# A change to a kernel

A Trainium2 kernel in raw Bass. Each change is traced through the code before it is run; then its result is given, and at the end why.

## The inputs

From the reference program:

~~~python
D_MODEL = 1024
BATCH = 1
SEQ = 1024
DEPTH = 1
N_Q_HEADS = 8
N_KV_HEADS = 2
HEAD_DIM = 64
WINDOW = 128
ATTN_BLOCK = WINDOW
ROPE_THETA = 10000.0
MLSTM_HEADS = 4
MLSTM_HEAD_DIM = 128
MLSTM_CHUNK = 64
CONV_WIDTH = 4
D_FF = -(-8 * D_MODEL // (3 * 256)) * 256
NORM_EPS = 1e-6
ATTN_Q_WIDTH = N_Q_HEADS * HEAD_DIM
ATTN_KV_WIDTH = N_KV_HEADS * HEAD_DIM
MLSTM_WIDTH = MLSTM_HEADS * MLSTM_HEAD_DIM
IN_SPLIT_SIZES = (ATTN_Q_WIDTH, ATTN_KV_WIDTH, ATTN_KV_WIDTH,
                  MLSTM_WIDTH, MLSTM_WIDTH, MLSTM_WIDTH, MLSTM_WIDTH,
                  MLSTM_HEADS, MLSTM_HEADS, D_MODEL, D_MODEL)
IN_WIDTH = sum(IN_SPLIT_SIZES)
RET_HEADS = 8
DSA_HEADS = 8
RET_WIDTH = RET_HEADS * HEAD_DIM
DSA_WIDTH = DSA_HEADS * HEAD_DIM
MIX_WIDTH = RET_WIDTH + DSA_WIDTH
IDX_HEADS = 8
IDX_DIM = 64
TOPK_MAX = 256
RET_CHUNK = 128
Q_BLOCK = 128
D_FF_2 = 2816
CONV_WIDTH_2 = 3
EPS = 1e-6
_drawn_inputs = setup_inputs
def setup_inputs(seed=0):
    out = dict(first_inputs(seed))
    for name, value in second_inputs(seed + 1).items():
        if name != "x":
            out[name + "_2"] = value
    return out
def setup_inputs(seed=0):
    import zlib
    import numpy as np
    out = dict(_drawn_inputs(seed))
    spreads = {}
    factors = {'conv_b': 8.0,
     'attn_sinks': 7.722,
     'mix_norm_post_2': 4.027,
     'ffn_norm_pre_2': 3.753,
     'ffn_norm_post_2': 5.511,
     'conv_b_2': 7.57}
    for name, (base, spread) in spreads.items():
        noise = np.random.default_rng([zlib.crc32(name.encode()), seed]).standard_normal(out[name].shape)
        drawn = base * np.exp(spread * noise) if base else spread * noise
        out[name] = __import__('jax').numpy.asarray(drawn.astype(out[name].dtype))
    for name, factor in factors.items():
        out[name] = (out[name] * factor).astype(out[name].dtype)
    return out
~~~

## The kernel

This version passes the check below. Parts that the changes do not touch are left out, as marked.

~~~python
import itertools
import numpy as np
from contextlib import ExitStack
import concourse.bass as bass
from concourse import mybir
F32 = mybir.dt.float32
R32 = mybir.dt.float32r
I32 = mybir.dt.int32
ALU = mybir.AluOpType
ACT = mybir.ActivationFunctionType
AX = mybir.AxisListType
P = 128
SEQ = 1024
D = 1024
TB = SEQ // P
KD = D // P
HALF = SEQ // 2
EPS = 1e-6
NEG = -1e30
QH, KVH, HD = 8, 2, 64
MH, MD = 4, 128
# ... lines 22 to 31 left out
class Chain:
    def __init__(self, eng, sem):
        self.eng, self.sem, self.base, self.k, self.i, self.per = eng, sem, 0, 0, None, 0
# ... lines 35 to 45 left out
        at = self.base + self.k
        self.eng.wait_ge(self.sem, at if self.i is None else self.i * self.per + at)
class Core:
    def __init__(self, nc, dram):
        self.nc, self.dram, self.n, self.sems, self.cursor = nc, dram, 0, [], 0
        self.base = -(-nc.sbuf_base // 64) * 64
    def sem(self, name):
        self.n += 1
        self.sems.append(self.nc.alloc_semaphore(name=f"{name}_{self.n}"))
        return self.sems[-1]
# ... lines 56 to 59 left out
    def lay(self, kb, name, shape, dt=F32):
        self.n += 1
        return self.nc.alloc_sbuf_tensor_at(f"sb_{name}_{self.n}", shape, dt, offset=self.base + int(kb * 1024))
    def sb(self, scope, name, shape, dt=F32):
        at = self.cursor
        size = int(np.prod(shape[1:])) * (2 if dt == mybir.dt.bfloat16 else 4)
        self.cursor += -(-size // 64) * 64
        scope.callback(setter, self, at)
        self.n += 1
        return self.nc.alloc_sbuf_tensor_at(f"sb_{name}_{self.n}", shape, dt, offset=self.base + at)
def setter(core, at):
    core.cursor = min(core.cursor, at)
class Pair:
    def __init__(self, hi, lo):
        self.hi, self.lo = hi, lo
    def __getitem__(self, i):
        return Pair(self.hi[i], self.lo[i])
class Halves:
    def __init__(self, core, kb, name):
        self.parts = [Pair(core.lay(kb + 32 * n, f"{name}_hi{n}", [P, KD, HALF], R32), core.lay(kb + 32 * n + 16, f"{name}_lo{n}", [P, KD, HALF], R32))
                      for n in range(2)]
    def half(self, k, hf):
        return self.parts[hf][:, k, :]
# ... lines 83 to 85 left out
    nc.tensor.matmul(out, stationary.hi, moving.hi, start=start, stop=False)
    nc.tensor.matmul(out, stationary.hi, moving.lo, start=False, stop=False)
    return nc.tensor.matmul(out, stationary.lo, moving.hi, start=False, stop=stop)
# ... lines 89 to 92 left out
def in_chunks(eng, round_, chain=None, per=0):
    with eng.Fori(0, TB - 1) as n:
        if chain:
            chain.start(n, per)
        round_(n, True)
# ... lines 98 to 157 stand in the diff
        self.core, self.wt, self.acc, self.modc, self.cst, self.col = core, wt, acc, modc, cst, col
        self.hf_gain, self.post = hf_gain, post
        self.got = [core.sem(f"late_got{u}") for u in range(4)]
        self.used, self.ready, self.summed = (core.sem(n) for n in ("late_used", "late_ready", "late_summed"))
        self.wv = core.dram["w_ada"].rearrange("a (k p) n -> p (a k) n", p=P)
    def load(self, sp, parts):
        for n in range(parts[0] * KD, (parts[1]) * KD):
            if n >= 4:
                sp.wait_ge(self.used, n - 3)
            sp.dma_start(self.wt[:, n % 4, :], self.wv[:, n % KD, (2 + n // KD) * D:(3 + n // KD) * D]).then_inc(self.got[n % 4], 16)
    def add_up(self, dve, chain, first, last):
        nc, wt, acc = self.core.nc, self.wt, self.acc
        for n in range(first, last):
            j, k = n // KD, n % KD
            dve.wait_ge(self.got[n % 4], (n // 4 + 1) * 16)
            if k == 0 and j >= 2:
                dve.wait_ge(self.summed, j - 1)
# ... lines 175 to 179 left out
            dve.sem_inc(self.used, 1)
            if k == KD - 1:
                dve.sem_inc(self.ready, 1)
    def sum_up(self, pe, part):
        pe.wait_ge(self.ready, part + 1)
# ... lines 185 to 187 left out
        last.then_inc(self.summed, 1)
    def finish(self, dve, chain):
        nc, modc, col = self.core.nc, self.modc, self.col
        dve.wait_ge(self.summed, self.PARTS)
        chain(nc.vector.tensor_tensor(modc[:, 2 * KD:6 * KD], self.core.ps[:, 7, 0:4 * KD], col("b_ada")[:, 2 * KD:6 * KD], ALU.add))
# ... lines 193 to 268 stand in the diff
        self.posf = core.sb(scope, "posf", [P, TB])
        self.ang = core.sb(scope, "ang", [P, TB, HD // 2])
        self.turns = core.sb(scope, "turns", [P, 2, TB, HD // 2])
        self.rest = core.sb(scope, "rest", [P, 2, TB, HD // 2])
        self.reduced, self.waves = core.sem("reduced"), core.sem("waves")
    def reduce(self, dve, chain):
# ... lines 275 to 278 left out
        for part in self.zeros:
# ... lines 280 to 294 left out
        dve.sem_inc(self.reduced, 1)
    def sines(self, act):
        act.wait_ge(self.reduced, 1)
        for half in range(2):
            part = slice(half * HD // 2, (half + 1) * HD // 2)
# ... lines 300 to 306 stand in the diff
        w = Pair(core.sb(scope, "w_hi", [P, KD, 512], R32), core.sb(scope, "w_lo", [P, KD, 512], R32))
        if cos is not None:
            m1 = core.sb(scope, "rope_cos", [P, 512])
            m2 = core.sb(scope, "rope_sin", [P, 512])
            rr = core.sb(scope, "rotated", [P, 2, 512])
        raw_got = [core.sem(f"raw_got{k}") for k in range(KD)]
        hi_done, split_done, k_used = core.sem("hi_done"), core.sem("split_done"), core.sem("k_used")
        gemm_done, dve_read, act_read = core.sem("gemm_done"), core.sem("dve_read"), core.sem("act_read")
        rr_ready, turned, turn_out, own = core.sem("rr_ready"), core.sem("turned"), core.sem("turn_out"), core.sem("own")
# ... lines 316 to 329 left out
            if t == TB - 1:
                eng.wait_ge(k_used, (c + 1) * KD)
            else:
                eng.wait_ge(gemm_done, c * (TB - 1) + t + 1)
# ... lines 334 to 349 stand in the diff
            def _(pe):
                def turn(n):
                    c, t = items[n]
                    m = turn_no[n]
                    if m is None:
                        return
                    pe.wait_ge(rr_ready, m + 1)
                    if m >= 2:
                        pe.wait_ge(turn_out, m - 1)
                    for j in range(chunks[c]["turned"]):
# ... lines 360 to 366 stand in the diff
                        if act_at[n - 4]:
                            pe.wait_ge(act_read, act_at[n - 4])
                    for k in range(KD):
                        if t == 0:
                            pe.wait_ge(split_done, c * KD + k + 1)
# ... lines 372 to 385 left out
            def _(dve):
                chain = Chain(dve, own)
                def split(c):
                    for k in range(KD):
# ... lines 390 to 396 stand in the diff
                    ropes = chunks[c].get("ropes")
                    if not ropes:
                        if late:
                            late.add_up(dve, chain, late_at[n], late_at[n + 1])
# ... lines 401 to 403 left out
                    for q, (at, heads, *_) in enumerate(ropes):
# ... lines 405 to 408 left out
                        lo = sin[:, t:t + 1, 0:HD // 2].to_broadcast([P, heads, HD // 2])
                        hi = sin[:, t:t + 1, HD // 2:HD].to_broadcast([P, heads, HD // 2])
                        nc.vector.tensor_tensor(a, src, co, ALU.mult).then_inc(own, 1)
                        nc.vector.tensor_tensor(b[:, :, 0:HD // 2], src[:, :, HD // 2:HD], lo, ALU.mult).then_inc(own, 1)
                        nc.vector.tensor_tensor(b[:, :, HD // 2:HD], src[:, :, 0:HD // 2], hi, ALU.mult).then_inc(own, 1)
                        chain.k += 3
                    dve.wait_ge(own, chain.k)
                    dve.sem_inc(dve_read, 1)
# ... lines 417 to 419 left out
                    for q, (at, heads, outs) in enumerate(ropes):
                        for head, to in outs(heads):
                            cs = slice(at + head * HD, at + head * HD + (heads * HD if len(outs(heads)) == 1 else HD))
                            o = slice(to, to + cs.stop - cs.start)
                            nc.vector.tensor_tensor(to_rows[:, o], m1[:, cs], m2[:, cs], ALU.add).then_inc(own, 1)
                            chain.k += 1
                    dve.wait_ge(own, chain.k)
                    if m is not None:
                        dve.sem_inc(rr_ready, 1)
# ... lines 429 to 433 left out
            def _(act):
                def split(c):
                    for k in range(KD):
                        act.wait_ge(raw_got[k], 16 * sum(len(ch["cols"]) for ch in chunks[:c + 1]))
                        if c:
                            act.wait_ge(k_used, (c - 1) * KD + k + 1)
                        nc.scalar.activation(w.hi[:, k, 0:width[c]], raw[:, k, 0:width[c]], ACT.Copy).then_inc(hi_done, 1)
                def out(n):
                    m = turn_no[n]
                    if m is None:
                        return
                    c, t = items[n]
                    act.wait_ge(turned, m + 1)
# ... lines 447 to 453 stand in the diff
                    for at, wide, dst, func, scale in chunks[c].get("copies", ()):
                        product(act, c, t)
                        if chunks[c].get("ropes"):
# ... lines 457 to 460 left out
                        nc.scalar.activation(to, src, func, scale=scale).then_inc(act_read, 1)
                    if n:
                        out(n - 1)
                out(len(items) - 1)
# ... lines 465 to 470 stand in the diff
    def __init__(self, core, places, if_rows, b_i, b_f, cst, lane, b, gcol, dec, v_ones):
        self.core, self.nc, self.cst, self.if_rows, self.b_i, self.b_f = core, core.nc, cst, if_rows, b_i, b_f
        self.lane, self.b, self.gcol, self.dec, self.v_ones = lane, b, gcol, dec, v_ones
# ... lines 474 to 477 left out
        (self.turned, self.abs_ready, self.exp_out, self.ln_done, self.rows_ready, self.exp_done, self.g_turned) = (core.sem(n) for n in (
            "gates_turned", "abs_ready", "gate_exp", "ln_done", "gate_rows_ready", "gate_exps", "g_turned"))
# ... lines 480 to 496 left out
    def rows(self, dve, chain):
        nc, chunk, each = self.nc, self.chunk, self.each
        lane, b, m, keep, mprev, last_less = self.lane, self.b, self.m, self.lane[0:MH], self.mprev, self.last_less
# ... lines 500 to 528 left out
        for q, at in enumerate(LANES):
# ... lines 530 to 545 left out
def window_phase(core, at, h, wv, qT, kT, v, sink, yaT, taps, conv_bias, qkT, soT, gates_of, cst):
    nc, lay = core.nc, core.lay
# ... lines 548 to 556 left out
    mx, neg, sd, es, den, part = (small[:, n] for n in range(6))
# ... lines 558 to 560 left out
     pv_done, o_read, ot_done, ya_out, own, passed) = (core.sem(n) for n in (
        "tile_done", "base_done", "taps_done", "silu_done", "o_done", "hi_done", "split_done", "s_done", "s_read", "neg_ready", "sunk", "exp_done",
        "t_done", "t_out_act", "t_out_dve", "pv_done", "o_read", "ot_done", "ya_out", "own", "passed"))
    ps = lambda j: core.ps[:, 2 * j:2 * j + 2, :].rearrange("p b n -> p (b n)")
    column = lambda m: OFF_MQK + m * P if m < n_qk else OFF_MO + (m - n_qk) * P if m < M else OFF_GA
    with nc.Block() as block:
        @block.sync
        def _(sp):
            for m in range(M + 1):
                if m >= 2:
                    sp.wait_ge(split_done, m - 1)
                sp.dma_start(raw[:, m % 2], wv[:, :, column(m):column(m) + P]).then_inc(w_got[m % 2], 16)
        @block.gpsimd
        def _(pool):
            for m in range(M + 1):
                pool.wait_ge(w_got[m % 2], 16 * (m // 2 + 1))
                if m >= 2:
                    pool.wait_ge(mm_done, 2 * m - 2)
                split_tile(nc, pool, passed, hi_done, m + 1, raw[:, m % 2], w[:, m % 2], split_done)
        @block.tensor
        def _(pe):
            def steps(s, first, last):
                m, hf = s // 2, s % 2
# ... lines 584 to 595 left out
            def scores(u):
# ... lines 597 to 599 left out
                for q in range(4):
                    pair, base = (4 * g + q) // 2, HD * (q % 2)
                    rows = slice(base, base + HD)
# ... lines 603 to 605 left out
            def turn(u):
                pe.wait_ge(exp_done, 5 * u + 5)
                if u:
                    pe.wait_ge(o_read, u)
                if u >= 2:
                    pe.wait_ge(ya_out, u // 2)
                for c in range(2):
                    for j in range(4):
                        last = nc.tensor.transpose(core.ps[:, 6 + c, j * P:(j + 1) * P], pr[:, u % 2, j, c * P:(c + 1) * P], cst["ident"])
                last.then_inc(t_done, 1)
# ... lines 616 to 627 left out
                    last = nc.tensor.transpose(core.ps[:, 7, j * P:(j + 1) * P], ob[:, 2 * j:2 * j + 2, :], cst["ident"])
# ... lines 629 to 759 left out
def recurrent_phase(core, at, h, wv, wba, wbm, qT, kT, v, R, gcol, dec, yaT, soT, w_norm, ya, ym, mT, spill, next_w, cst):
    nc, lay = core.nc, core.lay
# ... lines 762 to 777 left out
     ya_lo, ym_hi, ym_lo, own, passed) = (core.sem(n) for n in (
        "gate_done", "sig_done", "hi_done", "split_done", "wb_split", "br_done", "merged", "r_done", "s_done", "k_turned", "inter_done",
        "intra_done", "state_done", "w0_ready", "w_ready", "sw_ready", "kw_ready", "inter_out", "state_ready", "num_read", "h_ready",
        "centred", "squared", "sums", "rooted", "rows_ready", "h_turned", "y_out", "ya_hi", "ya_lo", "ym_hi", "ym_lo", "own", "passed"))
# ... lines 782 to 787 left out
    with nc.Block() as block:
# ... lines 789 to 826 left out
        def _(pool):
# ... lines 828 to 842 left out
                nc.gpsimd.tensor_tensor(var, var, cst["minus_half"][:, 0:MH], ALU.pow).then_inc(rooted, 1)
            gate_split(1)
            for st in range(STEPS):
# ... lines 846 to 848 left out
                T = at_step(st, 3, 2 * KD, KD + 1)
# ... lines 850 to 887 left out
                    last = nc.tensor.transpose(core.ps[:, 4, hd * MD:(hd + 1) * MD], kT[:, hd, n * L:(n + 1) * L], cst["ident"])
# ... lines 889 to 915 left out
                    last = nc.tensor.transpose(core.ps[:, 2, hd * MD:(hd + 1) * MD], v[:, n, hd, 0:MD], cst["ident"])
# ... lines 917 to 1057 left out
            def weights(n):
                act.wait_ge(w0_ready, n + 1)
                if n:
                    act.wait_ge(sw_ready, n)
                for hd in range(MH):
                    nc.scalar.activation(w1[:, hd], w0[:, hd], ACT.Exp, bias=gcol[:, n, 0, hd:hd + 1]).then_inc(w_ready, 1)
# ... lines 1064 to 1104 left out
class Up:
    CONV, UNITS = 2, 2
    def __init__(self, core, at, h, wg, wu, spill, late, next_w, conv=None):
        self.core, self.nc, self.h, self.sources, self.spill, self.late, self.conv = core, core.nc, h, (wg, wu), spill, late, conv
        base, more_at = at
        lay = core.lay
# ... lines 1111 to 1117 left out
        self.sums = [Pair(lay(base + a, f"h_sum_hi{n}", [P, 4, HALF], R32), lay(base + a + 8, f"h_sum_lo{n}", [P, 4, HALF], R32))
                     for n, a in enumerate((0, 32, 48))]
# ... lines 1120 to 1125 left out
        self.by_dve = 3 if conv else 5
# ... lines 1127 to 1134 left out
        (self.pair_sum, self.pair_hi, self.pair_lo, self.m_done, self.copied, self.part, self.gate_done, self.conv_base, self.conv_taps, self.pool_pair) = (
            core.sem(n) for n in ("pair_sums", "pair_hi_done", "pair_lo_done", "m_done", "copied", "part", "gate_done", "conv_base", "conv_taps", "pool_pair"))
# ... lines 1137 to 1182 left out
        def load(i, s):
            cols = bass.ds(i * (2 * P) + 2 * self.CONV * P, 2 * P)
            sp.dma_start(self.pairs_raw[:, s], self.sources[s][:, :, cols]).then_inc(self.pair_got[s], 16)
# ... lines 1186 to 1215 left out
        at = i * 14 + (7 * s + p + 1)
        pool.wait_ge(self.pair_hi, at)
        a, b, op = self.factors(s, p)
        src = a if op is None else self.tmp[:, (5 * s + p) % 2, :].rearrange("p (k c) -> p k c", c=P)
# ... lines 1220 to 1229 left out
        nc.gpsimd.tensor_scalar(self.units[:, 0], closing.cst["ident"], 1.0, 0.0, ALU.mult, ALU.add)
        nc.gpsimd.tensor_scalar(self.units[:, 1], closing.cst["ident"], -1.0, 0.0, ALU.mult, ALU.add).then_inc(self.units_made, 1)
# ... lines 1232 to 1246 left out
        nc, core, h = self.nc, self.core, self.h
        def first(n, hf, turned=()):
# ... lines 1249 to 1379 left out
                def free(j):
                    if s:
                        act.wait_ge(self.spilled[j], i * 16 + 16 * self.CONV)
                    else:
                        act.wait_ge(self.act_done, i * 2 + (2 * self.CONV - 1 + j))
# ... lines 1385 to 1446 left out
        chain = Chain(dve, self.own)
# ... lines 1448 to 1460 left out
        def old(i, j, before=lambda: None):
# ... lines 1462 to 1551 left out
    def __init__(self, core, at, tile, kt, wv, gain, mix, x_dram, out_dram, cst, h=None, h_gain=None, h_shift=None, late_banks=(5, 7, 1, 3), first=None, acts=None):
        self.core, self.nc, self.tile, self.kt, self.wv, self.gain, self.mix = core, core.nc, tile, kt, wv, gain, mix
        self.x_dram, self.out_dram, self.cst, self.h, self.h_gain, self.h_shift = x_dram, out_dram, cst, h, h_gain, h_shift
        lay = core.lay
# ... lines 1556 to 1561 left out
        self.junk = lay(at["small"], "junk", [P, D], mybir.dt.bfloat16)
        small = lay(at["small"] + 2, "sums", [P, 5 * TB])
        self.ssq = small[:, 0:2 * TB].rearrange("p (t c) -> p t c", c=2)
        self.rs, self.ms, self.rs2 = (small[:, n * TB:(n + 1) * TB] for n in (2, 3, 4))
# ... lines 1566 to 1570 left out
        self.x_got = [core.sem(f"x_got{t}") for t in range(TB)]
# ... lines 1572 to 1614 left out
        src, a, raw, w = self.parts(u)
# ... lines 1616 to 1630 left out
        src, a, raw, w = self.parts(u)
# ... lines 1632 to 1634 left out
        src, a, raw, w = self.parts(u)
# ... lines 1636 to 1650 left out
    def sp(self, sp, ahead=None):
# ... lines 1652 to 1690 left out
        stage = 0 if u < kt else 1 + (u - kt) // kt
# ... lines 1692 to 1709 left out
            last = nc.tensor.matmul(self.core.ps[:, 6 + k // 4, k % 4 * P:(k % 4 + 1) * P], self.cst["ones"],
                                    self.mix[:, 0, k * P:(k + 1) * P], start=True, stop=True)
# ... lines 1712 to 1722 left out
    def turn(self, pe, n):
        half, ring = (0, 2) if n < KD else (1, len(self.late_banks))
        if n % KD == 0:
            pe.wait_ge(self.y_ready, 4 * half + 4)
        if n % KD >= ring:
            pe.wait_ge(self.val_ready, n - ring + 1)
        for t in range(4):
            last = self.nc.tensor.transpose(self.core.ps[:, self.turn_bank(n), t * P:(t + 1) * P],
                                            self.mix[:, 4 * half + t, n % KD * P:(n % KD + 1) * P], self.cst["ident"])
        last.then_inc(self.turned, 1)
# ... lines 1733 to 1735 left out
        part = slice(c * HALF, (c + 1) * HALF)
# ... lines 1737 to 1754 left out
        part = self.h.half(n % KD, n // KD)
# ... lines 1756 to 1762 left out
            nc.vector.tensor_scalar(self.mix[:, 0, k * P:(k + 1) * P], self.cst["ident"], self.gain[:, k:k + 1], None,
                                    ALU.mult).then_inc(self.diag_ready, 1)
# ... lines 1765 to 1889 left out
        def _(sp):
            def ahead(u):
                if u in (1, 2, 4, 6):
                    up.load_first(sp, (1, 2, 4, 6).index(u))
            closing.sp(sp, ahead)
            closing.store(sp, 1)
            up.sp(sp)
        @block.tensor
        def _(pe):
            closing.pe(pe)
            up.pe(pe, closing)
        @block.vector
        def _(dve):
            closing.dve(dve)
            closing.dve_tail(dve)
            up.dve(dve)
        @block.scalar
        def _(act):
            closing.act(act)
            closing.act_tail(act)
            up.act(act)
        @block.gpsimd
        def _(pool):
            def ahead(u):
                if u in (1, 3, 5, 7):
                    up.split_first(pool, u // 2)
            pool.sem_inc(up.split_done, 2)
            closing.pool(pool, ahead)
            closing.pool_tail(pool)
            up.pool(pool, closing)
# ... lines 1920 to 1922 left out
        def _(sp):
            closing.sp(sp)
            closing.store(sp, 1)
            sp.wait_ge(closing.stored[0], 64)
            sp.wait_ge(closing.stored[1], 64)
        @block.tensor
        def _(pe):
            closing.pe(pe)
        @block.vector
        def _(dve):
            closing.dve(dve)
            dve.wait_ge(closing.x_done, TB)
        @block.scalar
        def _(act):
            closing.act(act)
        @block.gpsimd
        def _(pool):
            closing.pool(pool)
# ... lines 1941 to 2300 left out
SPAN = [(t + 1) * P for t in range(TB)]
AT = [sum(SPAN[:t]) for t in range(TB)]
# ... lines 2303 to 2310 left out
    def __init__(self, core, scope, bias, tops):
        self.core, self.nc, self.bias, self.tops = core, core.nc, bias, tops
        self.cand, self.later, self.fell = (core.sb(scope, n, [P, NP_], I32) for n in ("cand", "later", "fell"))
        self.sign, self.cnt, self.need = (core.sb(scope, n, [P, NP_]) for n in ("sign", "cnt", "need"))
        at = core.cursor
        self.masks = core.sb(scope, "masks", [P, sum(SPAN[t] for t in PICKED)], mybir.dt.bfloat16)
        self.eq, self.cum = (core.lay(at / 1024 + 4 * n, name, [P, SEQ]) for n, name in enumerate(("eq", "cum")))
        self.gt = core.sb(scope, "gt", [P, SEQ], mybir.dt.bfloat16)
        self.masked, self.counted, self.above, self.summed, self.chosen, self.joined, self.marked, self.signed, self.cut = (core.sem(n) for n in (
            "masked", "counted", "above", "summed", "chosen", "joined", "marked", "signed", "cut"))
# ... lines 2321 to 2413 left out
    def load(self, sp, r, spilled):
        if r >= 2:
            sp.wait_ge(self.o_done, r - 1)
        sp.wait_ge(spilled[r % 2], 16 * (r // 2 + 1))
        sp.dma_start(self.kr[:, r % 2, :], self.k_d[0, r * P:(r + 1) * P, :]).then_inc(self.kr_got[r % 2], 16)
        sp.wait_ge(spilled[r % 2], 16 * ((TB + r) // 2 + 1))
        sp.dma_start(self.vr[:, r % 2, :], self.v_d[0, r * P:(r + 1) * P, :]).then_inc(self.vr_got[r % 2], 16)
# ... lines 2421 to 2686 left out
                def weights(c, first, last):
                    for k in range(first, last):
                        n = c * KD + k
                        if n >= 4:
                            sp.wait_ge(lo_done, n - 3)
                        sp.dma_start(raw[:, n % 4, :], wv[:, k, starts[c]:starts[c] + W]).then_inc(raw_got[n % 4], 16)
# ... lines 2693 to 3072 left out
def block_kernel(nc, dram, out, const_names, ret_names):
    tile_of = lambda w: w.rearrange("a (k p) n -> p (a k) n", p=P)
    wide_of = lambda names: sum(w for _, w in names)
    blk = lambda t: slice(t * P, (t + 1) * P)
    whole = lambda heads: [(0, 0)]
    H, FREE, X = 7.5, 7.5 + 64, 7.5 + 160
    with ExitStack() as ctx:
# ... lines 3080 to 3082 left out
        def work_at(kb):
            core.cursor = int(kb * 1024)
        stream = [nc.dram_tensor(f"stream{n}", [1, SEQ, D], F32, kind="Internal").ap() for n in range(3)]
        consts = core.sb(ctx, "consts", [P, wide_of(const_names)])
        cols = core.sb(ctx, "cols", [P, wide_of(small_layouts())])
        ones = core.sb(ctx, "ones", [P, P])
        pos, bif, sink = core.sb(ctx, "pos", [P, TB], I32), core.sb(ctx, "bif", [MH, 2]), core.sb(ctx, "sink", [P, 2, 4])
        modc, post = core.sb(ctx, "mod", [P, 6 * KD]), core.sb(ctx, "post", [P, 2, KD])
        hm_gain, hf_gain = core.sb(ctx, "hm_gain", [P, KD]), core.sb(ctx, "hf_gain", [P, KD])
        squares = core.sb(ctx, "mean_squares", [P, TB])
        assert core.cursor <= H * 1024
        cst = {**views(consts, const_names), "ones": ones[:, :]}
        by_name = views(cols, small_layouts())
# ... lines 3096 to 3114 stand in the diff
                 copies=[(2 * HD, 2 * HD, lambda t: v[:, 1 + t, :], ACT.Copy, 1.0),
                         (4 * HD, 2 * MH, lambda t: if_rows[:, t, :], ACT.Copy, 1.0)]),
            dict(cols=[(OFF_QA, OFF_KV)], ropes=[(0, QH, whole)], turned=4, out=lambda t: qT[:, :, blk(t)]),
            dict(cols=[(OFF_MV, OFF_MO)], copies=[(0, 4 * MD, lambda t: v_rows[:, t, :, 0:MD], ACT.Copy, 1.0)]),
# ... lines 3119 to 3131 left out
        recurrent_phase(core, dict(raw=FREE + 98, w=w_tiles, wb_raw=FREE + 32.5, wb=FREE + 52.5, sg=(FREE + 62, FREE + 134.25), work=FREE + 122, sq=FREE + 52.5),
# ... lines 3133 to 3135 left out
                        nc.dram_tensor("gates_kept", [2 * KD, P, HALF], F32, kind="Internal").ap(), tile_of(dram["w_out"])[:, 0, :], cst)
# ... lines 3137 to 3149 left out
        cos, sin = (tab[n].rearrange("p (t e) -> p t e", t=TB) for n in ("cos2", "sin2"))
# ... lines 3151 to 3156 left out
        bias = lay(FREE + 42.5, "bias", [P, sum(SPAN)])
# ... lines 3158 to 3169 left out
        spill = [nc.dram_tensor(f"spill{n}", [1, SEQ, RH * HD], F32, kind="Internal").ap() for n in range(2)]
# ... lines 3171 to 3196 left out
def shape_constants():
    import numpy as np
    p = np.arange(128)
    rows = p[:, None]
# ... lines 3201 to 3210 left out
    cos, sin = np.cos(ang), np.sin(ang)
# ... lines 3212 to 3223 left out
def kernel(**inputs):
# ... lines 3225 to 3239 left out
    dram = {n: nc.dram_tensor(f"in_{n}", a.shape, _mybir.dt.from_np(a.dtype), kind="ExternalInput").ap() for n, a in arrays.items()}
# ... lines 3241 to 3244 left out
~~~

## The check

Each version is built for the chip and then run in the instruction-level simulator with its race detector on. The run must end, and the outputs must be finite and agree with the reference within bounds. A version can fail by a data race, a semaphore race, a deadlock, NaN or inf, wrong values, a read of memory that it has not written, or a refusal by the build. The simulator fills memory that was never written with NaN and refuses most reads of bytes that still belong to an earlier tile.

## Change 1, to the kernel above

~~~diff
--- before.py
+++ after.py
@@ -98,60 +98,157 @@
         if chain:
             chain.end(TB - 1)
     round_(TB - 1, False)
-def ada_phase(core, modc, cst, col, hm_gain, x_sb, ms, angles_of):
-    nc, dr = core.nc, core.dram
-    with ExitStack() as scope:
-        wt = core.sb(scope, "wada", [P, 8, D])
-        acc = core.sb(scope, "acc", [P, 2, D])
-        junk, squared = core.sb(scope, "junk", [P, D], mybir.dt.bfloat16), core.sem("squared")
-        wa_got, wa_used = [core.sem(f"wa_got{u}") for u in range(8)], core.sem("wa_used")
-        acc_ready, summed, own, x_got = core.sem("acc_ready"), core.sem("summed"), core.sem("own"), core.sem("x_got")
-        wv = dr["w_ada"].rearrange("a (k p) n -> p (a k) n", p=P)
-        angles = angles_of(scope)
-        with nc.Block() as block:
-            @block.scalar
-            def _(act):
-                angles.sines(act)
-                act.wait_ge(x_got, 16 * TB)
-                for t in range(TB):
-                    nc.scalar.activation(junk[:, :], x_sb[:, t, :], ACT.Square, scale=D ** -0.5, accum_out=ms[:, t:t + 1]).then_inc(squared, 1)
-                    act.wait_ge(squared, t + 1)
-            @block.sync
-            def _(sp):
-                for n in range(2 * KD):
-                    if n == 8:
-                        for t in range(TB):
-                            sp.dma_start(x_sb[:, t, :], dr["x"][0, t * P:(t + 1) * P, :]).then_inc(x_got, 16)
-                    if n >= 8:
-                        sp.wait_ge(wa_used, n - 7)
-                    sp.dma_start(wt[:, n % 8, :], wv[:, n % KD, n // KD * D:(n // KD + 1) * D]).then_inc(wa_got[n % 8], 16)
-            @block.vector
-            def _(dve):
-                chain = Chain(dve, own)
-                angles.reduce(dve, chain)
-                for n in range(2 * KD):
-                    j, k = n // KD, n % KD
-                    dve.wait_ge(wa_got[n % 8], 16 * (n // 8 + 1))
-                    if k == 0:
-                        ins = nc.vector.tensor_scalar(acc[:, j, :], wt[:, n % 8, :], col("c")[:, 0:1], None, ALU.mult)
-                    else:
-                        ins = nc.vector.scalar_tensor_tensor(acc[:, j, :], wt[:, n % 8, :], col("c")[:, k:k + 1],
-                                                             acc[:, j, :], ALU.mult, ALU.add)
-                    chain(ins)
-                    dve.sem_inc(wa_used, 1)
-                    if k == KD - 1:
-                        dve.sem_inc(acc_ready, 1)
-                dve.wait_ge(summed, 2)
-                chain(nc.vector.tensor_tensor(modc[:, 0:2 * KD], core.ps[:, 0, 0:2 * KD], col("b_ada")[:, 0:2 * KD], ALU.add))
-                chain(nc.vector.scalar_tensor_tensor(hm_gain[:, :], modc[:, KD:2 * KD], 1.0, col("g_pre_mix"), ALU.add, ALU.mult))
-            @block.tensor
-            def _(pe):
-                for j in range(2):
-                    pe.wait_ge(acc_ready, j + 1)
-                    for n in range(KD):
-                        last = nc.tensor.matmul(core.ps[:, 0, j * KD + n:j * KD + n + 1],
-                                                acc[:, j, n * P:(n + 1) * P], cst["ones"][:, 0:1], start=True, stop=True)
-                    last.then_inc(summed, 1)
+class Opening:
+    POOLED = (6, 7, 13, 14, 15)
+    HIGHS = (0, 1, 6, 2, 3, 4, 7, 5, 8, 9, 13, 10, 14, 11, 12, 15)
+    def __init__(self, core, at, loads, rest, modc, cst, col, hm_gain, h, ms, angles):
+        self.core, self.nc, self.loads, self.rest = core, core.nc, loads, rest
+        self.modc, self.cst, self.col, self.hm_gain, self.h, self.ms, self.angles = modc, cst, col, hm_gain, h, ms, angles
+        lay = core.lay
+        self.x = [lay(kb, f"x_rows{n}", [P, 4, D]) for n, kb in enumerate(at["x"])]
+        self.xT = [lay(kb, f"x_turned{n}", [P, KD, HALF]) for n, kb in enumerate(at["xT"])]
+        self.wt = lay(at["wt"], "wada", [P, 8, D])
+        self.acc, self.junk = lay(at["acc"], "acc", [P, 2, D]), lay(at["acc"] + 8, "junk", [P, D], mybir.dt.bfloat16)
+        self.rs = lay(at["acc"] + 10, "rs", [P, TB])
+        self.wv = core.dram["w_ada"].rearrange("a (k p) n -> p (a k) n", p=P)
+        self.x_got, self.wa_got = ([core.sem(f"{name}{n}") for n in range(8)] for name in ("x_got", "wa_got"))
+        (self.const_got, self.rest_got, self.ones_set, self.wa_used, self.acc_ready, self.direct, self.summed, self.squared, self.root, self.y_ready,
+         self.turned, self.kept, self.mod_ready, self.val_ready, self.val_pool, self.hi_made, self.lo_made, self.lo_pool, self.own) = (core.sem(n) for n in (
+            "const_got", "rest_got", "ones_set", "wa_used", "acc_ready", "direct", "summed", "squared", "root", "y_ready", "turned", "kept",
+            "mod_ready", "val_ready", "val_pool", "hi_made", "lo_made", "lo_pool", "opening_own"))
+        self.by_dve = [n for n in range(2 * KD) if n not in self.POOLED]
+    def part(self, n):
+        return self.xT[n // KD][:, n % KD, :], self.h.half(n % KD, n // KD)
+    def ready(self, pe, hf):
+        for sem, mine in ((self.lo_made, self.by_dve), (self.lo_pool, self.POOLED)):
+            pe.wait_ge(sem, sum(n // KD <= hf for n in mine))
+    def sync(self, sp, weights):
+        for dst, src in self.loads:
+            sp.dma_start(dst, src).then_inc(self.const_got, 16)
+        for t in range(TB):
+            sp.dma_start(self.x[t // 4][:, t % 4, :], self.core.dram["x"][0, t * P:(t + 1) * P, :]).then_inc(self.x_got[t], 16)
+        for n in range(2 * KD):
+            if n == KD:
+                weights()
+            if n == 2 * KD - 1:
+                sp.wait_ge(self.direct, 1)
+            elif n >= KD:
+                sp.wait_ge(self.wa_used, n - KD + 1)
+            sp.dma_start(self.wt[:, n % 8, :], self.wv[:, n % KD, n // KD * D:(n // KD + 1) * D]).then_inc(self.wa_got[n % 8], 16)
+        for dst, src in self.rest:
+            sp.dma_start(dst, src).then_inc(self.rest_got, 16)
+        sp.wait_ge(self.rest_got, 16 * len(self.rest))
+    def tensor(self, pe):
+        nc, ps = self.nc, self.core.ps
+        def turn(hf):
+            for n in range(hf * KD, hf * KD + KD):
+                if n >= 6:
+                    pe.wait_ge(self.kept, n - 5)
+                for t in range(4):
+                    if n % KD == 0:
+                        pe.wait_ge(self.y_ready, hf * 4 + t + 1)
+                    last = nc.tensor.transpose(ps[:, 2 + n % 6, t * P:(t + 1) * P], self.x[hf][:, t, n % KD * P:(n % KD + 1) * P], self.cst["ident"])
+                last.then_inc(self.turned, 1)
+        def sums(j):
+            pe.wait_ge(self.acc_ready, j + 1)
+            for n in range(KD):
+                nc.tensor.matmul(ps[:, 0, j * KD + n:j * KD + n + 1], self.acc[:, j, n * P:(n + 1) * P], self.cst["ones"][:, 0:1], start=True, stop=True)
+            pe.wait_ge(self.wa_got[7], 16 * (j + 1))
+            for n in range(KD):
+                last = nc.tensor.matmul(ps[:, 1, j * KD + n:j * KD + n + 1], self.wt[:, 7, n * P:(n + 1) * P], self.col("c")[:, 7:8], start=True, stop=True)
+            last.then_inc(self.direct, 1)
+        pe.wait_ge(self.ones_set, 1)
+        pe.wait_ge(self.const_got, 16 * len(self.loads))
+        turn(0)
+        sums(0)
+        turn(1)
+        sums(1)
+    def vector(self, dve, split):
+        nc, modc, ps, col = self.nc, self.modc, self.core.ps, self.col
+        chain = Chain(dve, self.own)
+        nc.vector.memset(self.cst["ones"], 1.0).then_inc(self.ones_set, 1)
+        dve.wait_ge(self.const_got, 16 * len(self.loads))
+        self.angles.reduce(dve, chain)
+        for n in range(2 * KD):
+            j, k = n // KD, n % KD
+            if k == KD - 1:
+                dve.sem_inc(self.acc_ready, 1)
+                if j == 0:
+                    split()
+                continue
+            dve.wait_ge(self.wa_got[k], 16 * (j + 1))
+            if k == 0:
+                ins = nc.vector.tensor_scalar(self.acc[:, j, :], self.wt[:, k, :], col("c")[:, 0:1], None, ALU.mult)
+            else:
+                ins = nc.vector.scalar_tensor_tensor(self.acc[:, j, :], self.wt[:, k, :], col("c")[:, k:k + 1], self.acc[:, j, :], ALU.mult, ALU.add)
+            chain(ins)
+            dve.sem_inc(self.wa_used, 1)
+        dve.wait_ge(self.direct, 2)
+        chain(nc.vector.tensor_tensor(modc[:, 0:2 * KD], ps[:, 0, 0:2 * KD], col("b_ada")[:, 0:2 * KD], ALU.add))
+        chain(nc.vector.tensor_tensor(modc[:, 0:2 * KD], ps[:, 1, 0:2 * KD], modc[:, 0:2 * KD], ALU.add))
+        chain(nc.vector.scalar_tensor_tensor(self.hm_gain[:, :], modc[:, KD:2 * KD], 1.0, col("g_pre_mix"), ALU.add, ALU.mult))
+        dve.sem_inc(self.mod_ready, 1)
+        for m in range(len(self.by_dve) + 1):
+            if m < len(self.by_dve):
+                n = self.by_dve[m]
+                x, k = self.part(n)[0], n % KD
+                dve.wait_ge(self.kept, n + 1)
+                nc.vector.tensor_scalar(x, x, self.hm_gain[:, k:k + 1], modc[:, k:k + 1], ALU.mult, ALU.add).then_inc(self.val_ready, 1)
+            if m:
+                n = self.by_dve[m - 1]
+                x, part = self.part(n)
+                dve.wait_ge(self.val_ready, m)
+                dve.wait_ge(self.hi_made, self.HIGHS.index(n) + 1)
+                nc.vector.tensor_tensor(part.lo, x, part.hi.bitcast(F32), ALU.subtract).then_inc(self.lo_made, 1)
+    def scalar(self, act, split):
+        nc = self.nc
+        for t in range(TB):
+            act.wait_ge(self.x_got[t], 16)
+            if t:
+                act.wait_ge(self.squared, t)
+            nc.scalar.activation(self.junk[:, :], self.x[t // 4][:, t % 4, :], ACT.Square, scale=D ** -0.5, accum_out=self.ms[:, t:t + 1]).then_inc(self.squared, 1)
+        act.wait_ge(self.root, 2)
+        for t in range(4):
+            row = self.x[0][:, t, :]
+            nc.scalar.activation(row, row, ACT.Copy, scale=self.rs[:, t:t + 1]).then_inc(self.y_ready, 1)
+        def keep(hf):
+            for n in range(hf * KD, hf * KD + KD):
+                act.wait_ge(self.turned, n + 1)
+                nc.scalar.activation(self.part(n)[0], self.core.ps[:, 2 + n % 6, :], ACT.Copy).then_inc(self.kept, 1)
+        keep(0)
+        split()
+        keep(1)
+        self.angles.sines(act)
+        for n in self.HIGHS:
+            x, part = self.part(n)
+            if n in self.POOLED:
+                act.wait_ge(self.val_pool, self.POOLED.index(n) + 1)
+            else:
+                act.wait_ge(self.val_ready, self.by_dve.index(n) + 1)
+            nc.scalar.activation(part.hi, x, ACT.Copy).then_inc(self.hi_made, 1)
+    def gpsimd(self, pool):
+        nc, ms, rs = self.nc, self.ms, self.rs
+        pool.wait_ge(self.const_got, 16 * len(self.loads))
+        for half in range(2):
+            at = slice(4 * half, 4 * half + 4)
+            pool.wait_ge(self.squared, 4 * half + 4)
+            nc.gpsimd.tensor_scalar(rs[:, at], ms[:, at], EPS, 1.0, ALU.add, ALU.mult).then_inc(self.root, 1)
+            pool.wait_ge(self.root, 2 * half + 1)
+            nc.gpsimd.tensor_tensor(rs[:, at], rs[:, at], self.cst["minus_half"][:, 0:4], ALU.pow).then_inc(self.root, 1)
+        pool.wait_ge(self.root, 4)
+        pool.wait_ge(self.y_ready, 4)
+        for t in range(4, TB):
+            row = self.x[1][:, t - 4, :]
+            nc.gpsimd.tensor_scalar(row, row, rs[:, t:t + 1], None, ALU.mult).then_inc(self.y_ready, 1)
+        pool.wait_ge(self.mod_ready, 1)
+        for m, n in enumerate(self.POOLED):
+            x, part = self.part(n)
+            k = n % KD
+            pool.wait_ge(self.kept, n + 1)
+            nc.gpsimd.tensor_scalar(x, x, self.hm_gain[:, k:k + 1], self.modc[:, k:k + 1], ALU.mult, ALU.add).then_inc(self.val_pool, 1)
+            pool.wait_ge(self.val_pool, m + 1)
+            pool.wait_ge(self.hi_made, self.HIGHS.index(n) + 1)
+            nc.gpsimd.tensor_tensor(part.lo, x, part.hi.bitcast(F32), ALU.subtract).then_inc(self.lo_pool, 1)
 class LateMod:
     PARTS = 4
     def __init__(self, core, wt, acc, modc, cst, col, hf_gain, post):
@@ -193,76 +290,6 @@
         chain(nc.vector.scalar_tensor_tensor(self.hf_gain[:, :], modc[:, 4 * KD:5 * KD], 1.0, col("g_pre_ffn"), ALU.add, ALU.mult))
         chain(nc.vector.tensor_tensor(self.post[:, 0], modc[:, 2 * KD:3 * KD], col("g_post_mix"), ALU.mult))
         chain(nc.vector.tensor_tensor(self.post[:, 1], modc[:, 5 * KD:6 * KD], col("g_post_ffn"), ALU.mult))
-def norm_phase(core, x_sb, h, gain, shift, cst, ms, load=None):
-    nc = core.nc
-    RING = 4
-    with ExitStack() as scope:
-        val = core.sb(scope, "values", [P, RING, HALF])
-        rs = core.sb(scope, "rs", [P, TB])
-        y_ready, hi_done, root = core.sem("y_ready"), core.sem("hi_done"), core.sem("root")
-        turned, val_ready, split_done = core.sem("turned"), core.sem("val_ready"), core.sem("split_done")
-        loaded = core.sem("loaded")
-        with nc.Block() as block:
-            @block.sync
-            def _(sp):
-                if load:
-                    sp.dma_start(*load).then_inc(loaded, 16)
-                    sp.wait_ge(loaded, 16)
-            @block.gpsimd
-            def _(pool):
-                nc.gpsimd.tensor_scalar(rs[:, :], ms[:, :], EPS, 1.0, ALU.add, ALU.mult).then_inc(root, 1)
-                pool.wait_ge(root, 1)
-                nc.gpsimd.tensor_tensor(rs[:, :], rs[:, :], cst["minus_half"], ALU.pow).then_inc(root, 1)
-                for n in range(2 * KD):
-                    pool.wait_ge(val_ready, n + 1)
-                    nc.gpsimd.tensor_scalar(h.half(n % KD, n // KD).hi, val[:, n % RING, :], 1.0, 0.0,
-                                            ALU.mult, ALU.add).then_inc(hi_done, 1)
-            @block.scalar
-            def _(act):
-                for n in range(2 * KD):
-                    k = n % KD
-                    act.wait_ge(turned, n + 1)
-                    if n >= RING:
-                        act.wait_ge(split_done, n - RING + 1)
-                    nc.scalar.activation(val[:, n % RING, :], core.ps[:, n % 8, :], ACT.Identity, scale=gain[:, k:k + 1],
-                                         bias=shift[:, k:k + 1] if shift is not None else 0.0).then_inc(val_ready, 1)
-            @block.vector
-            def _(dve):
-                dve.wait_ge(root, 2)
-                for t in range(TB):
-                    nc.vector.tensor_scalar(x_sb[:, t, :], x_sb[:, t, :], rs[:, t:t + 1], None, ALU.mult).then_inc(y_ready, 1)
-                for n in range(2 * KD):
-                    part = h.half(n % KD, n // KD)
-                    dve.wait_ge(val_ready, n + 1)
-                    dve.wait_ge(hi_done, n + 1)
-                    nc.vector.tensor_tensor(part.lo, val[:, n % RING, :], part.hi.bitcast(F32), ALU.subtract).then_inc(split_done, 1)
-                dve.wait_ge(split_done, 2 * KD)
-            @block.tensor
-            def _(pe):
-                for n in range(2 * KD):
-                    k, hf = n % KD, n // KD
-                    if n >= 8:
-                        pe.wait_ge(val_ready, n - 7)
-                    for t in range(4):
-                        if k == 0:
-                            pe.wait_ge(y_ready, hf * 4 + t + 1)
-                        last = nc.tensor.transpose(core.ps[:, n % 8, t * P:(t + 1) * P],
-                                                   x_sb[:, hf * 4 + t, k * P:(k + 1) * P], cst["ident"])
-                    last.then_inc(turned, 1)
-def const_phase(core, cst, loads):
-    nc = core.nc
-    got, set_ = core.sem("const_got"), core.sem("ones_set")
-    with nc.Block() as block:
-        @block.sync
-        def _(sp):
-            for dst, src in loads:
-                sp.dma_start(dst, src).then_inc(got, 16)
-            sp.wait_ge(got, 16 * len(loads))
-        @block.vector
-        def _(dve):
-            if cst:
-                nc.vector.memset(cst["ones"], 1.0).then_inc(set_, 1)
-                dve.wait_ge(set_, 1)
 class Angles:
     def __init__(self, core, scope, cst, pos, cos, sin, zeros):
         self.nc, self.cst, self.pos, self.cos, self.sin, self.zeros = core.nc, cst, pos, cos, sin, zeros
@@ -300,7 +327,7 @@
             self.nc.scalar.activation(self.cos[:, :, part], self.rest[:, 0], ACT.Sin).then_inc(self.waves, 1)
             self.nc.scalar.activation(self.sin[:, :, part], self.rest[:, 1], ACT.Sin, scale=(-1.0, 1.0)[half]).then_inc(self.waves, 1)
         act.wait_ge(self.waves, 4)
-def rows_phase(core, h, wv, chunks, cos, sin, cst, late=None):
+def rows_phase(core, stage, h, wv, chunks, cos, sin, cst, late=None):
     nc = core.nc
     with ExitStack() as scope:
         raw = core.sb(scope, "w_raw", [P, KD, 512])
@@ -334,16 +361,19 @@
         with nc.Block() as block:
             @block.sync
             def _(sp):
-                for c, ch in enumerate(chunks):
-                    if late and c == len(chunks) - 1:
-                        late.load(sp, (0, 1))
+                def weights(c):
                     for k in range(KD):
                         if c:
                             sp.wait_ge(split_done, (c - 1) * KD + k + 1)
                         at = 0
-                        for a, b in ch["cols"]:
+                        for a, b in chunks[c]["cols"]:
                             sp.dma_start(raw[:, k, at:at + b - a], wv[:, k, a:b]).then_inc(raw_got[k], 16)
                             at += b - a
+                stage.sync(sp, lambda: weights(0))
+                for c in range(1, len(chunks)):
+                    if late and c == len(chunks) - 1:
+                        late.load(sp, (0, 1))
+                    weights(c)
                 if late:
                     late.load(sp, (1, late.PARTS))
             @block.tensor
@@ -360,7 +390,10 @@
                         last = nc.tensor.transpose(core.ps[:, 4 + m % 2, j * P:(j + 1) * P],
                                                    rr[:, m % 2, j * P:(j + 1) * P], cst["ident"])
                     last.then_inc(turned, 1)
+                stage.tensor(pe)
                 for n, (c, t) in enumerate(items):
+                    if n in (0, 4):
+                        stage.ready(pe, n // 4)
                     if n >= 4:
                         if dve_at[n - 4]:
                             pe.wait_ge(dve_read, dve_at[n - 4])
@@ -390,7 +423,7 @@
                         dve.wait_ge(hi_done, c * KD + k + 1)
                         nc.vector.tensor_tensor(w.lo[:, k, 0:width[c]], raw[:, k, 0:width[c]],
                                                 w.hi[:, k, 0:width[c]].bitcast(F32), ALU.subtract).then_inc(split_done, 1)
-                split(0)
+                stage.vector(dve, lambda: split(0))
                 for n, (c, t) in enumerate(items):
                     if t == TB - 1 and c + 1 < len(chunks):
                         split(c + 1)
@@ -447,7 +480,7 @@
                     k = chunks[c]["turned"]
                     src = core.ps[:, 4 + m % 2, 0:k * P].rearrange("p (j q) -> p j q", q=P)
                     nc.scalar.activation(chunks[c]["out"](t), src, ACT.Copy).then_inc(turn_out, 1)
-                split(0)
+                stage.scalar(act, lambda: split(0))
                 for n, (c, t) in enumerate(items):
                     if t == TB - 1 and c + 1 < len(chunks):
                         split(c + 1)
@@ -465,6 +498,9 @@
                 if nt:
                     act.wait_ge(turn_out, nt)
                 act.wait_ge(act_read, max(na, 1))
+            @block.gpsimd
+            def _(pool):
+                stage.gpsimd(pool)
 L = P
 LANES = (0, 32, 64, 96)
 class Gates:
@@ -3096,19 +3132,19 @@
         col = by_name.__getitem__
         h = Halves(core, H, "h")
         rows = lay(X, "rows", [P, TB, D])
-        const_phase(core, cst, [(cols[:, :], dram["cols"]), (consts[:, :], dram["consts"]), (pos[:, :], dram["pos"]),
-                                (bif[:, :], dram["bif"]), (sink[:, :, :], dram["sink"])])
         w_in, w_in_2 = tile_of(dram["w_in"]), tile_of(dram["w_in_2"])
         cos, sin = lay(FREE + 32.5, "cos", [P, TB, HD]), lay(FREE + 34.5, "sin", [P, TB, HD])
         qT, kT, v = lay(FREE + 36.5, "qT", [P, 4, SEQ]), lay(FREE + 52.5, "kT", [P, 2, P + SEQ]), lay(FREE + 61.5, "v", [P, 1 + TB, 2 * HD])
-        work_at(H)
-        ada_phase(core, modc, cst, col, hm_gain, rows, squares,
-                  lambda scope: Angles(core, scope, cst, pos, cos, sin, (kT[:, :, 0:P], v[:, 0, :])))
-        work_at(FREE)
-        norm_phase(core, rows, h, hm_gain, modc[:, 0:KD], cst, squares)
+        work_at(FREE + 11)
+        early, last = 136, wide_of(const_names) - HD // 2
+        opening = Opening(core, dict(x=(FREE + 98, FREE + 120), xT=(FREE + 36.5, FREE + 16), wt=H + 32, acc=FREE),
+                          [(pos[:, :], dram["pos"]), (cols[:, :], dram["cols"]), (consts[:, 0:early], dram["consts"][:, 0:early]),
+                           (consts[:, last:], dram["consts"][:, last:])],
+                          [(consts[:, early:last], dram["consts"][:, early:last]), (bif[:, :], dram["bif"]), (sink[:, :, :], dram["sink"])],
+                          modc, cst, col, hm_gain, h, squares, Angles(core, ctx, cst, pos, cos, sin, (kT[:, :, 0:P], v[:, 0, :])))
         v_rows, if_rows = lay(FREE + 16, "v_rows", [P, TB, MH, MD + 1]), lay(FREE + 32.25, "if_rows", [P, TB, 2 * MH])
         work_at(FREE + 66)
-        rows_phase(core, h, w_in, [
+        rows_phase(core, opening, h, w_in, [
             dict(cols=[(OFF_KV, OFF_MQK), (OFF_IF, OFF_GA)],
                  ropes=[(0, KVH, lambda heads: [(0, 0), (1, HD), (1, 2 * HD), (0, 3 * HD)])],
                  turned=2, out=lambda t: kT[:, :, P + t * P:2 * P + t * P],
~~~

### Trace

1. Diff by hunk.
 - `ada_phase` is replaced by `Opening`: x rows, xT, `wt`, `acc`, `junk`, `rs`; PSUM banks 0 and 1 for sums, 2 to 7 for transposes; 19 semaphores plus `x_got[8]` and `wa_got[8]`.
 - `norm_phase` and `const_phase`, with their Block ends, are removed.
 - `rows_phase` takes `stage`, calls it on all five engines and adds a gpsimd body.
 - `block_kernel` places the Opening buffers, puts Angles at `work_at(FREE + 11)` in `ctx`, and splits the constant loads.

2. Weight slots. `n % 8` gives slot k. For n=8, `wa_used` >= 1; for n=14, >= 7. DVE increments it once per k in 0..6, so slot k is freed by its own multiply. Slot 7 is read by PE; n=15 waits `direct` >= 1, attached to the last matmul of `sums(0)`. `wa_got[7]` reaches 16, then 32. Closed.

3. Can transposes or sums deadlock? PE does turn(0), sums(0), turn(1), sums(1). n=6 waits `kept` >= 1, n=15 waits >= 10. ACT runs keep(0), `split()`, keep(1); split needs only `raw_got`, whose DMAs SP issues at n==8 after eight unguarded loads. DVE raises `acc_ready` before its own split, and that split waits for ACT's `hi_done`, which follows keep(0). No cycle.

4. Semaphores with two producers: `y_ready` gets 4 from ACT and 4 from Pool, but Pool runs `pool.wait_ge(self.y_ready, 4)` first. `root` comes from Pool only. Separate `val_pool` and `lo_pool` keep Pool's counts out of DVE's. `const_got` is awaited at its full 64. Closed.

5. HIGHS order. by_dve = 0..5, 8..12. The third high is n=6 and needs `val_pool` 1; Pool then waits `hi_made` 3. DVE at m=3 issues val 3, then lo 2 needs `hi_made` 4, and n=2 is index 3. n=7 is index 6, needing `val_pool` 2 after Pool finishes n=6. The last, n=15, needs `val_pool` 5 and Pool waits 16. It runs through.

6. Large overlaps, in KiB from FREE. `wt` at H+32 covers h half 1 exactly; its first hi write needs `mod_ready`, behind `direct` 2. x[0] is 98..114 and `w_lo` is also 98..114: DVE's lo follows ACT's hi, which follows `turned` 8, so x[0] has been read. x[1] is 120..136 and `rr` is 118..122; `rr` is written after a product, hence after turn(1). xT[0] is 36.5..52.5, the later qT. These close.

7. PSUM. Banks 2 to 7 could meet the first products, but `ready(0)` needs `lo_made` 6 and `lo_pool` 2, which need highs issued after keep(1). The modc adds each take one PSUM operand, as the Trainium skill's PSUM page requires of VectorE. Pool operands are all SBUF. Closed.

8. Is the Angles space free? Its size is near its gap, so bytes are added. `work_at(FREE + 11)` gives 82.5 KiB = 84480. `posf` takes 32 bytes, rounded to 64: ends 84544. `ang` 8*32*4 = 1024: ends 85568. `turns` 2*8*32*4 = 2048: ends 87616. `rest` 2048: ends 89664. xT[1] is at FREE+16 = 87.5 KiB = 89600. `lay` and `sb` add the same `self.base`, so the last 64 bytes of `rest`, which are `rest[:, 1, 7, 16:32]`, are the first 64 bytes of `xT[1]`, which are `xT[1][:, 0, 0:16]`.

9. Does time separate the two? `rest` is last used in `sines`: `self.nc.scalar.activation(self.sin[:, :, part], self.rest[:, 1], ACT.Sin, scale=(-1.0, 1.0)[half])`. In `scalar` the order is `keep(0)`, `split()`, `keep(1)`, `self.angles.sines(act)`. keep(1) at n=8 writes `self.part(8)[0]`, which is `xT[1][:, 0, :]`, all 512 columns. So the write precedes the read, and `reduce` on DVE, the producer of the angles, precedes both.

10. Is that write a race? DVE `reduce` precedes `acc_ready` 1, then PE `sums(0)`, turn(1), `turned` 9, then ACT's write: ordered. Between the n=8 write and the `sines` read on ACT, PE's n=14 waits `kept` >= 9, and ACT waits `turned` 15 before that read: ordered. DVE's in-place val n=8 is at m=6, after lo n=4 at m=5 waits `hi_made` 6, which ACT raises only after `sines` finishes: ordered. No unordered pair remains; the clobber occurs on every schedule.

11. What is read? The bytes are finite: normalised x, transposed. Sin is taken of these instead of the reduced angle, for token tile t=7 and frequencies 16 to 31. Both halves of the sin table are wrong there, 32 of 64 columns. The cos table uses `rest[:, 0]` and survives. RoPE of K and of Q in chunks with `ropes` takes `sin[:, t:t + 1, ...]`, so keys and queries of the last 128 tokens are rotated wrongly.

12. Remaining checks. `ones_set` covers the memset. `early, last` split the constants; the column names are left out, so that layout is not judged. `rest_got` is awaited by SP before the Block ends. `junk` ends at FREE+10 and `rs` at FREE+10.03, below Angles. The raw weights start at FREE+66, after `v` ends at FREE+66 exactly.

13. Forecast. The certain fault is the 64-byte overlap of `rest` and `xT[1]`: the values are written, initialised and ordered, so no race or NaN is expected, only wrong sines for tile 7. A complaint about bytes owned by another tile is a lesser possibility, as is an error small enough for the bounds. Wrong values are expected.

Verdict before the run: it gives wrong values (chance of passing: 14 in 100).

### Result

The version read memory that it had not written, or went out of bounds.

~~~text
RuntimeError: Attempt to read data for sbuf tensor sb_rest_25_73 (id: 30) accessed memory that's potentially conflicting with
  - sb_x_turned1_31_77 (line 62, 
~~~

## Trying a fix

Step 8 found it: `sb_rest_25_73` (id 30) ends at 89664, and `sb_x_turned1_31_77` begins at 89600; step 9 gives the overwrite. The message is cut after "line 62". The repair needs 64 bytes: room exists between `rs`, ending at 83488, and Angles, beginning at 84480.

~~~diff
--- before.py
+++ after.py
@@ -3136,5 +3136,5 @@
         cos, sin = lay(FREE + 32.5, "cos", [P, TB, HD]), lay(FREE + 34.5, "sin", [P, TB, HD])
         qT, kT, v = lay(FREE + 36.5, "qT", [P, 4, SEQ]), lay(FREE + 52.5, "kT", [P, 2, P + SEQ]), lay(FREE + 61.5, "v", [P, 1 + TB, 2 * HD])
-        work_at(FREE + 11)
+        work_at(FREE + 10.5)
         early, last = 136, wide_of(const_names) - HD // 2
         opening = Opening(core, dict(x=(FREE + 98, FREE + 120), xT=(FREE + 36.5, FREE + 16), wt=H + 32, acc=FREE),
~~~

Starting at FREE + 10.5, Angles runs from 83968 to 89152: 480 bytes above the end of `rs` and 448 below `xT[1]`. `sines` then reads the reduced angles, and no other placement moves. The remaining risk is a fault that the early stop hid, such as the split of `consts`, whose column layout is left out, or a semaphore pair in the overlapped opening. The traced waits make a pass likely. Chance of passing: 85 in 100.

The patched version failed with a data race.

~~~text
RaceCondition: Single-core race (core 0)
WRITE(sb_late_w_73_84) without proper synchronization with prior op READ(sb_acc_33_79) which is PE instruction #81, but this WRITE is only synchronized with PE instructions through #48. The current op is SDMA packets on HWDGE queue of SP (qSPDynamicHW) engines 0,1,2,3,4,5,6,7,8,9,10,11,12,13,14,15 (#56 on engine 0).
Prior Instruction I-348 :  PE Matmult wait:S[acc_ready_56]>=2 out=[dt.float32@psum_set+8:[[4096, 128], [1, 1]]] in=[dt.float32@sb_ones_3_51_set:[[128, 128], [1, 1]], dt.float32@sb_acc_33_79_set+1024:[[2048, 128], [1, 128]]] start_tensor_calc=True stop_tensor_calc=True tile_size=(128, 128) tile_position=(0, 0) 
[cut]
~~~

### A second try, on top of the first

The overlap of `rest` is gone; the early stop hid this race. `sb_late_w_73_84` is written over `sb_acc_33_79` while PE instruction #81, a matmul of `sums(1)`, may still read it; the message is cut. SP is ordered behind PE only through #48: 32 transposes of `turn(0)` plus 16 matmuls of `sums(0)`, by `sp.wait_ge(self.direct, 1)`. Before the last chunk `late.load(sp, (0, 1))` issues four DMAs without a wait of its own. The last `weights` call before it likely waits only for chunk 0's split, which precedes `sums(1)`. Removing the Block ends set it off. Four slots of [P, D] take 16 KiB, so `junk`, `rs` and Angles are likely covered too. Waiting for the whole opening therefore serves better than `direct` 2 alone.

~~~diff
--- before.py
+++ after.py
@@ -373,4 +373,5 @@
                 for c in range(1, len(chunks)):
                     if late and c == len(chunks) - 1:
+                        stage.ready(sp, 1)
                         late.load(sp, (0, 1))
                     weights(c)
~~~

`stage.ready(sp, 1)` waits for `lo_made` 11 and `lo_pool` 5. DVE's last lo follows `direct` 2 and a high issued after `sines`, so reads of `acc`, `junk`, `rs` and Angles are behind it. No deadlock arises: by then SP has issued every load the opening needs. A later unguarded overlap, or values affected by the split constants, could still show; most printed placements have been followed, so a pass is likelier. Chance of passing: 82 in 100.

The patched version passed the check.

The passing run confirms both edits together under the check; it was not run on a chip. Each message was gone after its edit. The wait cures the race by supplying the missing order, and gives up the overlap of the first late loads with the opening's end. `sp.wait_ge(self.direct, 2)` would order the reported read and, since `sums(1)` follows `turn(1)` and its waits on `y_ready`, the uses of `junk` and `rs` too; only the reads of Angles in `sines` would stay unordered. By the code `hi_made` 1 follows both `direct` 2 and `sines`, so the wait for every low orders more than these buffers need. That the late tiles also cover `junk`, `rs` and Angles is a guess at left-out lines. The chunk list is partly left out too, so that the last `weights` call waits only for chunk 0's split is inferred; the message's #48 agrees with it.

## Why change 1 failed

The first rule is the stated check: most reads of bytes that another tile has since overwritten are refused, as this one was, so that run stops before any comparison. In the kernel before the change, Angles came from the `ada_phase` cursor after `junk`, and that Block ended before `norm_phase`.

The second fault follows the rule that a DMA may overwrite bytes only after their earlier readers have finished, and where another engine reads them, something before the issue has to show it, such as a semaphore wait on the issuing engine or a Block end. The order in which SP issues its DMAs says nothing of PE. Before the change the Block of `ada_phase` ended before `rows_phase` began. With both in one Block, only waits on SP can hold `late.load` back.

By the code a chip would be harmed by the first fault: `sines` would take turned x values as angles and spoil part of the sin table for t = 7 (not run).

The trace in hindsight. Step 13 went wrong: "so no race or NaN is expected, only wrong sines for tile 7". It ranked wrong values first and made ownership of the bytes "a lesser possibility". The assumption was that initialised, ordered bytes pass the memory check and fail only at the comparison.

The stated check says otherwise: it "refuses most reads of bytes that still belong to an earlier tile". Step 9 had already established a read of `rest` after a write through `xT[1]`.

The first fault was found: steps 8 to 10 hold for it. Step 10's orderings rule out a race on that pair but do not make the read allowed.

The forecast of no race was also wrong, as the run after the first patch showed. Step 6 followed the overlaps among the opening and its Block's printed buffers, but no step asked when `late.load` may start now that it shares a Block with the opening. The patched version answers that with `stage.ready(sp, 1)`.

To carry over. When hand-placed buffers sit next to a cursor-allocated group, add the group's bytes with rounding against the next offset. If two names share bytes and one is written between the other's last write and a read through that other, forecast the memory check's refusal, which meets most such reads, not the later comparison of values. When a change removes a Block end, check that each later write into reused bytes, by a DMA or an engine, is ordered after their earlier readers and writers, and add a wait where nothing orders it yet.
